# Two-layer state-space mixer with dense and mixture-of-experts feed-forward

A Trainium2 kernel in raw Bass, and a series of changes to it. Each change is traced through the code, then its result is given.

Each of two layers normalises `x`, mixes it through a state-space branch and a gated branch, and adds an output projection; layer 0 adds a dense feed-forward, and layer 1 ends in an expert loop over gathered tokens. Feed-forward weights arrive in chunks: SP loads a chunk into one of six `raw` slots, ACT's `high` writes its float32r part into one of nine split slots, and the vector engine or gpsimd writes the remainder with `low`. PE multiplies with both halves, for the dense chunks in `split_mm`. The split slots `split_g`, `split_u` and `split_d` share bytes with `G`, `U` and `D`, which hold the mixer's weights and state-space matrices. Counting semaphores order everything: `raw_in`, `hi_done`, `lo_dve`, `lo_pool` and `chunk_used` for the chunks, and others such as `h_ready` and `xadd` for the activations.

## The inputs

The reference program's inputs, by name, type and shape:

~~~text
x_prompt: float32 [1, 256, 1024]
x_sample: float32 [8, 4, 1024]
state_ssm_re: float32 [2, 8, 32, 64]
state_ssm_im: float32 [2, 8, 32, 64]
norm_mix: float32 [2, 1024]
w_in: float32 [2, 1024, 1536]
ssm_a_re: float32 [2, 32, 64]
ssm_a_im: float32 [2, 32, 64]
ssm_log_dt: float32 [2, 32]
ssm_b_re: float32 [2, 32, 64, 16]
ssm_b_im: float32 [2, 32, 64, 16]
ssm_c_re: float32 [2, 32, 16, 64]
ssm_c_im: float32 [2, 32, 16, 64]
ssm_d: float32 [2, 32, 16]
glu_w: float32 [2, 32, 16, 32]
glu_b: float32 [2, 32, 32]
sgu_w: float32 [2, 8, 128, 128]
sgu_b: float32 [2, 8, 128]
sgu_ln_g: float32 [2, 8, 64]
sgu_ln_b: float32 [2, 8, 64]
out_norm_a: float32 [2, 512]
out_norm_b: float32 [2, 512]
w_out: float32 [2, 1024, 1024]
norm_ffn: float32 [2, 1024]
ffn_w_gate: float32 [1, 1024, 2752]
ffn_w_up: float32 [1, 1024, 2752]
ffn_w_down: float32 [1, 2752, 1024]
router_w: float32 [1, 1024, 8]
router_b: float32 [1, 8]
moe_w_gate: float32 [1, 8, 1024, 1376]
moe_w_up: float32 [1, 8, 1024, 1376]
moe_w_down: float32 [1, 8, 1376, 1024]
norm_final: float32 [1024]
~~~

## The kernel

This version passes the check below. Parts that the changes do not touch are left out, as marked.

~~~python
from contextlib import ExitStack
import numpy as np
import concourse.bass as bass
from concourse import mybir
F32 = mybir.dt.float32
F32R = mybir.dt.float32r
I32 = mybir.dt.int32
U32 = mybir.dt.uint32
ALU = mybir.AluOpType
ACT = mybir.ActivationFunctionType
AX = mybir.AxisListType
P = 128
DEPTH = 2
DM = 1024
KT = DM // P
BS, LS = 8, 4
NSAMP = BS * LS
NPROMPT = 256
T = NSAMP + NPROMPT
CH = 4
NCS = NSAMP // CH
NCP = NPROMPT // CH
NCH = NCS + NCP
TILES = [(0, NSAMP), (NSAMP, P), (NSAMP + P, P)]
MIX = DM // 2
MT = MIX // P
IN_W = 3 * MIX
NG, GH, NST = 32, 16, 64
NP = NG // 2
NH, HD = 8, 64
QC = 128
FF = 1376
FT = 11
NE = 8
EPS = 1e-6
PIECES = 4
FCH = [(0, 512), (512, 1024), (1024, FF)]
MAXPASS = 3
TAB = MAXPASS * NE + 1
TWO_PI = 6.283185307179586
C1 = 6.28125
C2 = TWO_PI - C1
ROUND = 12582912.0
PI_SAFE = 3.1415925
COLS = {}
# ... lines 46 to 51 left out
NCOL = _at
X_OUT = [0, 24]
X_DENSE = [8, 16]
X_MOE = 32
NRAW, NSPLIT = 6, 9
HALF_CHUNKS = 33
DENSE = 2 * HALF_CHUNKS
EXP_CHUNKS = 2 * KT + FT
PAIR = 2 * EXP_CHUNKS
SHIFT = 6
assert (DENSE + SHIFT) % NSPLIT == 0 and EXP_CHUNKS % NSPLIT == 0 and DENSE % NRAW == 0 and PAIR % NRAW == 0
POOL_SLOTS = (3, 7)
MPAIRS = 5
def by_pool(n):
    return (n + SHIFT) % NSPLIT in POOL_SLOTS
def lows_before(n, pool):
    return sum(by_pool(a) == pool for a in range(n))
PAIR_LOWS = {p: lows_before(DENSE + PAIR, p) - lows_before(DENSE, p) for p in (False, True)}
def bc(ap, n):
    return ap.unsqueeze(2).to_broadcast([ap.shape[0], ap.shape[1], n])
def rows(kk):
    return P if kk < FT - 1 else FF - P * (FT - 1)
def build(nc, x_d, consts_d, cols_d, misc_d, w_in_d, w_out_d, b_d, c_d, glu_d, ln_d, wst_d, wss_d,
# ... lines 75 to 77 left out
    with ctx:
        def sb(name, n, dt=F32):
            return ctx.enter_context(nc.sbuf_tensor(name, [P, n], dt))
        def sem(name):
            return ctx.enter_context(nc.semaphore(name))
        def over(*tensors):
            with ExitStack() as inner:
                return [inner.enter_context(nc.sbuf_tensor(name, [P, n], dt)) for name, n, dt in tensors]
        raw, split_g = over(("raw", NRAW * FF, F32), ("split_g", 2 * FF, F32R))
        G = sb("G", KT * IN_W)
        split_u, = over(("split_u", 8 * FF, F32R))
        U = sb("U", KT * FF)
        split_d, = over(("split_d", 8 * FF, F32R))
        D = sb("D", FT * DM)
        Md, = over(("Md", 2 * FT * T + KT * T, F32R))
        Me, = over(("Me", 9632, F32R))
        M = sb("M", 11584)
# ... lines 95 to 99 left out
        misc = sb("misc", 72)
        rs = sb("rs", 2 * T)
        sg = sb("sg", 2 * T)
        fin = sb("fin", 2 * NP * NCS)
        finp = sb("finp", 2 * NP)
        a4 = sb("a4", 2 * NP)
        hb2 = sb("hb2", DEPTH * 4)
        eps = sb("eps", 1)
        ni_sb = sb("ni_sb", 1, I32)
        x = xb[:, :].rearrange("p (k t) -> p k t", t=T)
        h = hb[:, :].rearrange("p (k t) -> p k t", t=T)
        ident = consts[:, 0:P]
        upper = consts[:, P:2 * P]
        strict = consts[:, 2 * P:3 * P]
# ... lines 114 to 118 left out
        wssv = M[0:NSAMP, 11328:11584].rearrange("p (h t) -> p h t", h=NH)
        def col(l, name, i=0, n=1):
            return cols[:, l * NCOL + COLS[name][0] + i:l * NCOL + COLS[name][0] + i + n]
        w_in = G[:, :].rearrange("p (k f) -> p k f", f=IN_W)
        w_out = D[:, 0:KT * DM].rearrange("p (k f) -> p k f", f=DM)
        BT = U[:, 0:4096].rearrange("p (r n s) -> p r n s", r=2, n=NP)
        CPX = U[:, 4096:9216].rearrange("p (r n s f) -> p r n s f", r=2, n=NP, s=CH + 1)
# ... lines 126 to 133 left out
        BPX = D[:, 0:4096].rearrange("p (r n s f) -> p r n s f", r=2, s=CH, n=NP)
# ... lines 135 to 143 left out
        def sv(i, n=1):
            return D[:, 7296 + 16 * i:7296 + 16 * (i + n)]
# ... lines 146 to 151 left out
        S = M[:, 4096:6432].rearrange("p (r n c) -> p r n c", r=2, n=NP)
# ... lines 153 to 172 left out
        def split_slot(n):
            s = (n + SHIFT) % NSPLIT
            where, k = {6: (split_g, 0), 7: (split_u, 0), 8: (split_u, 1), 0: (split_u, 2), 1: (split_u, 3),
                        2: (split_d, 0), 3: (split_d, 1), 4: (split_d, 2), 5: (split_d, 3)}[s]
            return where[:, 2 * k * FF:(2 * k + 1) * FF], where[:, (2 * k + 1) * FF:(2 * k + 2) * FF]
        def raw_slot(n):
            return raw[:, (n % NRAW) * FF:(n % NRAW + 1) * FF]
        def dense_chunk(n):
            c = n % HALF_CHUNKS
            if c < 4 * MPAIRS:
                return ("gate", "up")[c % 4 // 2], c // 4, c % 2, P, 4 * 2 * P
            if c < 4 * MPAIRS + 2:
                return ("gate", "up")[c % 2], MPAIRS, 0, P, KT * rows(FT - 1)
            kk = c - 4 * MPAIRS - 2
            return "down", kk, 0, rows(kk), DM
        def exp_chunk(c):
            if c < 2 * KT:
                return ("gate", "up")[c % 2], c // 2, P, FF
            return "down", c - 2 * KT, rows(c - 2 * KT), DM
# ... lines 192 to 207 left out
        ps = ctx.enter_context(nc.psum_tensor("ps", [P, 8, 512], F32))
        def bank(b, n=T, at=0):
            return ps[:, b, at:at + n]
        x_in = sem("x_in")
# ... lines 212 to 220 left out
        hi_done = sem("hi_done")
        lo_dve = sem("lo_dve")
        lo_pool = sem("lo_pool")
        chunk_used = sem("chunk_used")
        sq_ready = sem("sq_ready")
        ms_mm = sem("ms_mm")
        sd_ready = sem("sd_ready")
        h_ready = sem("h_ready")
        xadd = sem("xadd")
        dt_ready = sem("dt_ready")
        th_ready = sem("th_ready")
        mag_ready = sem("mag_ready")
        ang_ready = sem("ang_ready")
# ... lines 234 to 266 left out
        gu_mm = sem("gu_mm")
        silu_ready = sem("silu_ready")
        hid_ready = sem("hid_ready")
        hidh_ready = sem("hidh_ready")
        hidl_ready = sem("hidl_ready")
        dn_mm = sem("dn_mm")
        small = G[:, 11008:11168]
        lg_mm = sem("lg_mm")
        htok_mm = sem("htok_mm")
        tokh_ready = sem("tokh_ready")
        tokl_ready = sem("tokl_ready")
        d_ready = sem("d_ready")
        e_ready = sem("e_ready")
# ... lines 280 to 305 left out
        def wait_low(eng, n, base=None):
            pool = by_pool(n)
            k = lows_before(n, pool) + 1
            eng.wait_ge(lo_pool if pool else lo_dve, k if base is None else base * PAIR_LOWS[pool] + k)
        def dims(n):
            return dense_chunk(n)[3:] if n < DENSE else exp_chunk((n - DENSE) % EXP_CHUNKS)[2:]
        def per_expert(i, a, per, n):
            return i * (2 * per) + (per * a + n)
        def turn(n, i):
            return n if i is None else i * PAIR + n
        block = ctx.enter_context(nc.Block())
        @block.sync
        def _(sp):
# ... lines 319 to 322 left out
            def load_in(l):
                src = w_in_d[l].rearrange("(k p) f -> p k f", p=P)
                for j, (k0, k1, f) in enumerate([(0, 4, 0), (4, KT, 0), (0, KT, 2 * MIX), (0, KT, MIX)]):
                    sp.dma_start(w_in[:, k0:k1, f:f + MIX], src[:, k0:k1, f:f + MIX]).then_inc(w_in_in[j], 16)
            def load_out(l):
                src = w_out_d[l].rearrange("(k p) f -> p k f", p=P)
                for j in range(PIECES):
                    sp.dma_start(w_out[:, 2 * j:2 * j + 2, :], src[:, 2 * j:2 * j + 2, :]).then_inc(w_out_in[j], 16)
            def raw_free(n, i=None):
                wait_low(sp, n - NRAW, i)
            load_in(0)
            for l in range(DEPTH):
# ... lines 335 to 341 left out
                if l == 0:
                    for n in range(DENSE):
# ... lines 344 to 350 left out
                        else:
# ... lines 352 to 356 left out
                            else:
                                src = src[:, :, f0:f0 + rows(FT - 1)]
                                dst = raw_slot(n)[:, 0:w].rearrange("p (k f) -> p k f", k=KT)
                        sp.dma_start(dst, src).then_inc(raw_in[n % NRAW], 16)
                    sp.wait_ge(chunk_used, DENSE)
                    load_in(1)
            def load_expert_chunk(e, n, i):
                kind, k, r, w = exp_chunk((n - DENSE) % EXP_CHUNKS)
                src = {"gate": moe_g_d, "up": moe_u_d, "down": moe_d_d}[kind]
                if i is not None:
                    raw_free(n, i)
                sp.dma_start(raw_slot(n)[0:r, 0:w], src[e, k * P:k * P + r, :]).then_inc(raw_in[n % NRAW], 16)
            for n in range(NRAW):
                load_expert_chunk(0, DENSE + n, None)
# ... lines 371 to 381 left out
            for k in range(KT):
                if k < NRAW:
                    sp.wait_ge(raw_in[k], last_loads)
                sp.wait_ge(h_ready, 48 + k + 1)
                sp.dma_start(y_d[:, k, :], h[:, k, :]).then_inc(out_done, 16)
            sp.wait_ge(out_done, 16 * KT)
        @block.gpsimd
        def _(pool):
            n_chain = [0]
            def link(ins):
                n_chain[0] += 1
                ins.then_inc(pool_chain, 1)
                pool.wait_ge(pool_chain, n_chain[0])
            def low(n, i=None):
                r, w = dims(n)
                hi, lo = split_slot(n)
                pool.wait_ge(hi_done, turn(n + 1, i))
                pool.tensor_tensor(lo[0:r, 0:w], raw_slot(n)[0:r, 0:w], hi[0:r, 0:w].bitcast(F32),
                                   ALU.subtract).then_inc(lo_pool, 1)
            for l in range(DEPTH):
                if l:
                    pool.wait_ge(chunk_used, DENSE)
                for r in range(2):
                    pool.dma_start(BPX[:, r, :, 0, :], b_d[l, :, r]).then_inc(prep_in, 16)
# ... lines 406 to 420 left out
                while n < NCP:
# ... lines 422 to 432 left out
                    if n == NCP:
                        last.then_inc(rot_ready, 1)
                        break
                    link(last)
# ... lines 437 to 444 left out
                for s in range(CH):
# ... lines 446 to 455 left out
                    else:
                        last.then_inc(cp_ready, 1)
                pool.wait_ge(const_in, 48)
                pool.wait_ge(mix_in, 112 * (l + 1))
# ... lines 460 to 467 left out
                pool.dma_start(sp_d[l], finp[:, :]).then_inc(fin_out, 16)
                for n in range(DENSE if l == 0 else 0):
                    if by_pool(n):
                        low(n)
            pool.wait_ge(fin_out, 32 * DEPTH)
            pool.wait_ge(vn_out, 16 * DEPTH)
            pool.wait_ge(ni_ready, 1)
            turns = pool.value_load(ni_sb[0:1, 0:1], min_val=NE // 2, max_val=MAXPASS * NE // 2)
            with pool.Fori(0, turns) as i:
                for n in range(DENSE, DENSE + PAIR):
                    if by_pool(n):
                        low(n, i)
        @block.scalar
        def _(act):
            def squares(src, dst, k0, wait):
                for k in range(src.shape[1]):
                    wait(k)
                    act.activation(dst[:, k0 + k, :], src[:, k, :], ACT.Square).then_inc(sq_ready, 1)
            def root(n, b, width, slot):
                act.wait_ge(ms_mm, n + 1)
                act.activation(rs[:, slot * T:(slot + 1) * T], bank(b), ACT.Sqrt, bias=eps[:, 0:1],
                               scale=1.0 / width).then_inc(sd_ready, 1)
            def high(n, i=None):
                r, w = dims(n)
                c = 16 * (n // NRAW + 1)
                act.wait_ge(raw_in[n % NRAW], c if i is None else i * (16 * PAIR // NRAW) + c)
                if n >= NSPLIT:
                    act.wait_ge(chunk_used, turn(n - NSPLIT + 1, i))
                act.activation(split_slot(n)[0][0:r, 0:w], raw_slot(n)[0:r, 0:w], ACT.Copy).then_inc(hi_done, 1)
            def hidden_act(hf, p):
                n = (MPAIRS + 1) * hf + p
                nb, r = (2, P) if p < MPAIRS else (1, rows(FT - 1))
                buf = (sg, rs)[n % 2][0:r, 0:nb * T].rearrange("p (b t) -> p b t", b=nb)
                act.wait_ge(chunk_used, HALF_CHUNKS * hf + min(4 * p + 4, 4 * MPAIRS + 2))
                if n >= 2:
                    act.wait_ge(hidl_ready, n - 1)
                act.activation(buf, ps[0:r, 4 * (p % 2):4 * (p % 2) + nb, 0:T], ACT.Silu).then_inc(silu_ready, 1)
                act.wait_ge(hid_ready, n + 1)
                act.activation(hid_h[0:r, 2 * p:2 * p + nb, :], buf, ACT.Copy).then_inc(hidh_ready, 1)
            act.wait_ge(dve_chain, 1)
            for l in range(DEPTH):
                if l == 0:
                    act.wait_ge(x_in, 16)
                    squares(x, h, 0, lambda k: None)
                else:
                    squares(x, h, 0, lambda k: act.wait_ge(xadd, X_DENSE[1] + k + 1))
                root(4 * l, 0, DM, 0)
                act.wait_ge(const_in, 48)
                if l:
                    act.wait_ge(chunk_used, DENSE)
                act.activation(sv(0), col(l, "log_dt", 0, 16), ACT.Exp).then_inc(dt_ready, 1)
                act.wait_ge(th_ready, l + 1)
                act.activation(sv(3), sv(1), ACT.Exp)
                act.activation(sv(4), sv(1), ACT.Exp, scale=float(CH)).then_inc(mag_ready, 1)
                act.wait_ge(ang_ready, l + 1)
                act.activation(sv(7), sv(5), ACT.Sin)
                act.activation(sv(8), sv(6), ACT.Sin).then_inc(trig_ready, 1)
                for q in range(MT):
                    act.wait_ge(ua_mm, 4 * l + q + 1)
                    act.activation(ua[:, q, :], bank(q), ACT.Copy).then_inc(ua_ready, 1)
                if l:
                    act.wait_ge(vn_out, 16)
# ... lines 530 to 552 left out
                for q in range(MT):
                    act.wait_ge(ub_mm, 4 * l + q + 1)
                    act.activation(ub[:, q, :], bank(q), ACT.Gelu_apprx_tanh).then_inc(ub_ready, 1)
                for q in range(MT):
                    act.wait_ge(y_mm, 4 * l + q + 1)
                    act.activation(ua[:, q, :], bank((q + 1) % 4), ACT.Gelu_apprx_tanh).then_inc(y_ready, 1)
                for q in range(MT):
                    act.wait_ge(glu_mm, 4 * l + q + 1)
                    if q >= 2:
                        act.wait_ge(ya_ready, 4 * l + q - 1)
                    act.activation(sg[:, (q % 2) * T:(q % 2 + 1) * T], bank(2 if q % 2 == 0 else 0),
                                   ACT.Tanh, bias=hb2[:, 4 * l + q:4 * l + q + 1],
                                   scale=0.5).then_inc(th2_ready, 1)
                squares(ub, h, MT, lambda k: act.wait_ge(yb_ready, 4 * l + k + 1))
                squares(ua, h, 0, lambda k: act.wait_ge(ya_ready, 4 * l + k + 1))
                root(4 * l + 1, 4, MIX, 1)
                root(4 * l + 2, 5, MIX, 0)
                if l == 0:
                    high(0)
                    act.wait_ge(y_mm, 4)
                    for n in range(1, 5):
                        high(n)
                squares(x, sq2, 0, lambda k: act.wait_ge(xadd, X_OUT[l] + k + 1))
                root(4 * l + 3, 6, DM, 0)
                if l == 0:
                    for k in range(KT):
                        act.wait_ge(h_ready, 16 + k + 1)
                        act.activation(h_h[:, k, :], h[:, k, :], ACT.Copy).then_inc(hh_ready, 1)
                    act.wait_ge(wo_mm, 8)
                    for n in range(5, DENSE + NSPLIT):
                        if n >= NSPLIT:
                            hf, c = divmod(n - NSPLIT, HALF_CHUNKS)
                            if c < 4 * MPAIRS and c % 4 == 3:
                                hidden_act(hf, c // 4)
                            elif c == 4 * MPAIRS + 1:
                                hidden_act(hf, MPAIRS)
                        if n < DENSE:
                            high(n)
            act.wait_ge(vn_out, 32)
            for n in range(6):
                t = n // 2
                act.wait_ge(htok_mm, n + 1)
                act.activation(tok_h[0:TILES[t][1], t, (n % 2) * 512:(n % 2 + 1) * 512],
                               ps[0:TILES[t][1], n + 1, :], ACT.Copy).then_inc(tokh_ready, 1)
            act.wait_ge(d_ready, 1)
            act.activation(e1, cn, ACT.Exp).then_inc(e_ready, 1)
            def gathered_act(wait):
                for b in range(2):
                    act.wait_ge(gather_mm, wait(b + 1))
                    act.activation(hg_h[:, 4 * b:4 * b + 4, :],
                                   ps[:, 6 + b, :].rearrange("p (k s) -> p k s", s=P),
                                   ACT.Copy).then_inc(hgh_ready, 1)
            def output_act():
                for b in range(2):
                    act.activation(ye_h[:, 512 * b:512 * b + 512], ps[:, 6 + b, :], ACT.Copy,
                                   scale=gslot).then_inc(yeh_ready, 1)
            gathered_act(lambda b: b)
            act.wait_ge(zero_ready, 1)
            act.wait_ge(ni_ready, 1)
            turns = act.value_load(ni_sb[0:1, 0:1], min_val=NE // 2, max_val=MAXPASS * NE // 2)
            with act.Fori(0, turns) as i:
                for a in range(2):
                    for c in range(EXP_CHUNKS):
                        n = DENSE + EXP_CHUNKS * a + c
                        if c == NSPLIT - 1:
                            act.wait_ge(chunk_used, turn(n - NSPLIT + 1, i))
                            act.wait_ge(hgl_ready, per_expert(i, a, 2, 2))
                            output_act()
                        if c == 14 + NSPLIT:
# ... lines 622 to 624 left out
                        if c == 15 + NSPLIT:
                            gathered_act(lambda b: per_expert(i, a, 2, 2 + b))
                            for b in range(3):
# ... lines 628 to 634 left out
                                hh.then_inc(heth_ready, 1)
                        high(n, i)
            act.wait_ge(chunk_used, turns * PAIR + DENSE)
            output_act()
            act.wait_ge(xadd, 16 * turns + (X_MOE + 8))
            squares(x, h, 0, lambda k: None)
            root(8, 0, DM, 0)
        @block.tensor
        def _(pe):
            def mean_sum(src, k0, n, b, need):
                for k in range(n):
                    pe.wait_ge(sq_ready, need + k + 1)
                    mm = pe.matmul(bank(b), ones, src[:, k0 + k, :], start=(k == 0), stop=(k == n - 1))
                mm.then_inc(ms_mm, 1)
            def split_mm(out, w_hi, w_lo, x_hi, x_lo, start, stop):
                pe.matmul(out, w_hi, x_hi, start=start, stop=False)
                pe.matmul(out, w_hi, x_lo, start=False, stop=False)
                return pe.matmul(out, w_lo, x_hi, start=False, stop=stop)
            pe.wait_ge(const_in, 48)
            for l in range(DEPTH):
                mean_sum(h, 0, KT, 0, 24 * l)
                for q in range(MT):
                    for k in range(KT):
                        if q == 0:
                            pe.wait_ge(h_ready, 24 * l + k + 1)
                            pe.wait_ge(w_in_in[k // 4], 16 * (l + 1))
                        mm = pe.matmul(bank(q), w_in[:, k, q * P:(q + 1) * P], h[:, k, :],
# ... lines 662 to 758 left out
                for m in range(KT):
                    if m >= 4:
                        pe.wait_ge(xadd, X_OUT[l] + m - 3)
                    for k in range(KT):
                        if m == 0:
                            pe.wait_ge(h_ready, 24 * l + 8 + k + 1)
                            pe.wait_ge(w_out_in[k // 2], 16 * (l + 1))
                        mm = pe.matmul(bank(m % 4), w_out[:, k, m * P:(m + 1) * P], h[:, k, :],
# ... lines 767 to 769 left out
                if l == 0:
                    for hf in range(2):
                        n = HALF_CHUNKS * hf
                        for p in range(MPAIRS + 1):
# ... lines 774 to 778 left out
                            for z in range(2):
                                for k0 in range(0, KT, nk):
# ... lines 781 to 783 left out
                                    for m in range(nb):
                                        for k in range(nk):
                                            if n == 0 and m == 0 or n == 1 and m == 0:
                                                pe.wait_ge(hl_ready, k0 + k + 1)
                                            f = slice(m * P, m * P + r)
                                            mm = split_mm(ps[0:r, 4 * (p % 2) + 2 * z + m, 0:T],
# ... lines 790 to 794 left out
                        for kk in range(FT):
# ... lines 796 to 808 left out
                            n += 1
            pe.wait_ge(h_ready, 48)
            for t, (t0, n) in enumerate(TILES):
                for k in range(KT):
# ... lines 813 to 830 left out
            def gather(need_oh):
                pe.wait_ge(oh_ready, need_oh)
                for k in range(KT):
                    for t in (1, 2, 0):
                        n = TILES[t][1]
                        for z, part in enumerate((tok_h, tok_l)):
                            mm = pe.matmul(bank(6 + k // 4, P, (k % 4) * P), part[0:n, t, k * P:(k + 1) * P],
                                           oh[0:n, t, :], start=(t == 1 and z == 0), stop=(t == 0 and z == 1))
                    if k % 4 == 3:
                        mm.then_inc(gather_mm, 1)
            def scatter(k, yel, add):
                if k < 2:
                    pe.wait_ge(yel_ready, yel(k + 1))
                else:
                    pe.wait_ge(xadd, add(k - 1))
                f = slice(k * P, (k + 1) * P)
                pe.matmul(bank(6 + k % 2), ye_h[:, f], sgt, start=True, stop=False)
                pe.matmul(bank(6 + k % 2), ye_l[:, f], sgt, start=False, stop=True).then_inc(sc_mm, 1)
            gather(1)
            pe.wait_ge(ni_ready, 1)
# ... lines 851 to 912 left out
        def _(dve):
            n_chain = [0]
            def link(ins):
                n_chain[0] += 1
                ins.then_inc(dve_chain, 1)
                dve.wait_ge(dve_chain, n_chain[0])
            def tt(o, a, b, op):
                return dve.tensor_tensor(o, a, b, op)
            def normalise(n, slot, pairs):
                dve.wait_ge(sd_ready, n)
                r = rs[:, slot * T:(slot + 1) * T]
                link(dve.reciprocal(r, r))
                for dst, src, gain in pairs:
                    dve.scalar_tensor_tensor(dst, src, gain, r, ALU.mult, ALU.mult).then_inc(h_ready, 1)
            def add_to_x(k, b):
                tt(x[:, k, :], x[:, k, :], bank(b), ALU.add).then_inc(xadd, 1)
            def low(n, i=None):
                r, w = dims(n)
                hi, lo = split_slot(n)
                dve.wait_ge(hi_done, turn(n + 1, i))
                tt(lo[0:r, 0:w], raw_slot(n)[0:r, 0:w], hi[0:r, 0:w].bitcast(F32), ALU.subtract).then_inc(lo_dve, 1)
            def hidden_dve(hf, p):
                n = (MPAIRS + 1) * hf + p
                nb, r = (2, P) if p < MPAIRS else (1, rows(FT - 1))
                buf = (sg, rs)[n % 2][0:r, 0:nb * T].rearrange("p (b t) -> p b t", b=nb)
                b0 = 4 * (p % 2) + 2
                dve.wait_ge(silu_ready, n + 1)
                tt(buf, buf, ps[0:r, b0:b0 + nb, 0:T], ALU.mult).then_inc(hid_ready, 1)
                dve.wait_ge(hidh_ready, n + 1)
                tt(hid_l[0:r, 2 * p:2 * p + nb, :], buf, hid_h[0:r, 2 * p:2 * p + nb, :].bitcast(F32),
                   ALU.subtract).then_inc(hidl_ready, 1)
            link(dve.memset(eps[:, :], EPS))
            dve.wait_ge(const_in, 48)
            for l in range(DEPTH):
                dve.tensor_scalar(hb2[:, 4 * l:4 * l + 4], col(l, "glu_b2", 0, 4), 0.5, None, ALU.mult)
            for l in range(DEPTH):
                normalise(4 * l + 1, 0, [(h[:, k, :], x[:, k, :], col(l, "norm_mix", k)) for k in range(KT)])
                are, aim = col(l, "a_re", 0, 16), col(l, "a_im", 0, 16)
                dve.wait_ge(dt_ready, l + 1)
# ... lines 952 to 997 left out
                for s in range(CH):
# ... lines 999 to 1009 left out
                    else:
                        last.then_inc(bp_ready, 1)
                link(dve.memset(var[:, :], 1.0))
                dve.wait_ge(mix_in, 112 * (l + 1))
# ... lines 1014 to 1053 left out
                def v4(ap):
                    return ap.rearrange("p (n c) -> p n c", n=4)
                for q in range(MT):
# ... lines 1057 to 1074 left out
                    tt(or_, v4(wr), cr, ALU.mult)
                    link(tt(v4(tmp), v4(wi), ci, ALU.mult))
                    link(tt(or_, or_, v4(tmp), ALU.subtract))
                    tt(oi, v4(wi), cr, ALU.mult)
                    link(tt(v4(tmp), v4(wr), ci, ALU.mult))
                    tt(oi, oi, v4(tmp), ALU.add).then_inc(st_ready, 1)
                    if q == 2:
                        dve.wait_ge(k_mm, l + 1)
                        for pp in range(4):
                            a, b = 32 * pp, 32 * pp + 32
                            last = dve.tensor_copy(Kt[a:b, :, :, a:b],
                                                   ps[a:b, 0, :].rearrange("p (q s f) -> p q s f", q=MT, s=CH))
                        link(last)
                        for k in range(MT):
                            last = dve.scalar_tensor_tensor(Kt[:, k, 0, :], ident, col(l, "ssm_d", k), Kt[:, k, 0, :],
                                                            ALU.mult, ALU.add)
                        last.then_inc(k_ready, 1)
                dve.wait_ge(st_ready, 4 * (l + 1))
                dve.tensor_copy(finp[:, 0:NP], S[:, 0, :, NCH])
                dve.tensor_copy(finp[:, NP:2 * NP], S[:, 1, :, NCH]).then_inc(fin_ready, 1)
                for ft in range(MT):
                    dve.wait_ge(sgu_mm, 4 * l + ft + 1)
                    dve.wait_ge(ub_ready, 4 * l + ft + 1)
                    tt(ub[:, ft, :], ub[:, ft, :], bank(4 + ft), ALU.mult).then_inc(yb_ready, 1)
                for q in range(MT):
                    dve.wait_ge(th2_ready, 4 * l + q + 1)
                    s_ = sg[:, (q % 2) * T:(q % 2 + 1) * T]
                    link(dve.tensor_scalar(s_, s_, 0.5, 0.5, ALU.mult, ALU.add))
                    dve.scalar_tensor_tensor(ua[:, q, :], bank(1 if q % 2 == 0 else 3), col(l, "glu_b1", q), s_,
                                             ALU.add, ALU.mult).then_inc(ya_ready, 1)
                dve.wait_ge(ya_ready, 4 * (l + 1))
                dve.wait_ge(yb_ready, 4 * (l + 1))
                dve.wait_ge(sd_ready, 4 * l + 3)
                link(dve.reciprocal(rs[:, :], rs[:, :]))
                for k in range(KT):
                    src, gain = (ua, "out_norm_a") if k < MT else (ub, "out_norm_b")
                    slot = 0 if k < MT else 1
                    dve.scalar_tensor_tensor(h[:, k, :], src[:, k % MT, :], col(l, gain, k % MT),
                                             rs[:, slot * T:(slot + 1) * T],
                                             ALU.mult, ALU.mult).then_inc(h_ready, 1)
                for n in range(0 if l else 5):
                    if not by_pool(n):
                        low(n)
                for m in range(KT):
                    dve.wait_ge(wo_mm, 8 * l + m + 1)
                    add_to_x(m, m % 4)
                dve.wait_ge(xadd, X_OUT[l] + 8)
                normalise(4 * l + 4, 0, [(h[:, k, :], x[:, k, :], col(l, "norm_ffn", k)) for k in range(KT)])
                if l == 0:
                    for k in range(KT):
                        dve.wait_ge(hh_ready, k + 1)
                        tt(h_l[:, k, :], h[:, k, :], h_h[:, k, :].bitcast(F32), ALU.subtract).then_inc(hl_ready, 1)
                    for n in range(5, DENSE + NSPLIT):
                        if n >= NSPLIT:
                            hf, c = divmod(n - NSPLIT, HALF_CHUNKS)
                            if c < 4 * MPAIRS and c % 4 == 3:
                                hidden_dve(hf, c // 4)
                            elif c == 4 * MPAIRS + 1:
# ... lines 1133 to 1141 left out
                        if n < DENSE and not by_pool(n):
                            low(n)
                    dve.wait_ge(xadd, X_DENSE[1] + 8)
            for ap in (small[:, :], postab[:, :], gatetab[:, :]):
                last = dve.memset(ap, 0.0)
            link(last)
            dve.wait_ge(lg_mm, 1)
            for t, (_, n) in enumerate(TILES):
                last = tt(lg[0:n, t, :], ps[0:n, 0, 8 * t:8 * t + 8], rb[0:n, :], ALU.add)
            link(last)
            for t, (_, n) in enumerate(TILES):
                last = dve.max(m8[0:n, t, :], lg[0:n, t, :])
            link(last)
            for t, (_, n) in enumerate(TILES):
                dve.max_index(ixv[0:n, t, :], m8[0:n, t, :], lg[0:n, t, :])
            tt(cn, m8[:, :, 1], m8[:, :, 0], ALU.subtract).then_inc(d_ready, 1)
            dve.wait_ge(e_ready, 1)
            dve.wait_ge(d_ready, 1)
            link(dve.tensor_scalar(w0, e1, 1.0, None, ALU.add))
            link(dve.reciprocal(w0, w0))
            link(tt(w1, w0, e1, ALU.mult))
            for t, (_, n) in enumerate(TILES):
                link(dve.tensor_copy(ixf[0:n, t, 0:2], ixv[0:n, t, 0:2]))
                i0, i1 = ixf[0:n, t, 0:1], ixf[0:n, t, 1:2]
                i8 = iota[0:n, 0:NE]
                dve.tensor_scalar(mask[0:n, t, :], i8, i0, None, ALU.is_equal)
                dve.tensor_scalar(r8[0:n, t, :], i8, i1, None, ALU.is_equal)
                link(dve.tensor_scalar(gts[0:n, t, :], i8, i0, w0[0:n, t:t + 1], ALU.is_equal, ALU.mult))
                link(dve.scalar_tensor_tensor(gts[0:n, t, :], r8[0:n, t, :], w1[0:n, t:t + 1], gts[0:n, t, :],
                                              ALU.mult, ALU.add))
                tt(mask[0:n, t, :], mask[0:n, t, :], r8[0:n, t, :], ALU.add).then_inc(mask_ready, 1)
            for n in range(6):
                t, f = n // 2, slice((n % 2) * 512, (n % 2 + 1) * 512)
                w = TILES[t][1]
                dve.wait_ge(tokh_ready, n + 1)
                tt(tok_l[0:w, t, f], ps[0:w, n + 1, :], tok_h[0:w, t, f].bitcast(F32),
                   ALU.subtract).then_inc(tokl_ready, 1)
            dve.wait_ge(mask_ready, 3)
            dve.wait_ge(pos_mm, 1)
# ... lines 1181 to 1194 left out
            def one_hots(i):
                for t, (_, n) in enumerate(TILES):
                    last = dve.tensor_scalar(oh[0:n, t, :], iota[0:n, :], pos[0:n, t, bass.ds(i, 1)], None,
                                             ALU.is_equal)
                last.then_inc(oh_ready, 1)
            def gated_one_hots(i):
                for t, (_, n) in enumerate(TILES):
                    last = dve.tensor_scalar(goh[0:n, t, :], iota[0:n, :], pos[0:n, t, bass.ds(i, 1)],
                                             gat[0:n, t, bass.ds(i, 1)], ALU.is_equal, ALU.mult)
                last.then_inc(goh_ready, 1)
            def gathered_dve(wait):
                for b in range(2):
                    dve.wait_ge(hgh_ready, wait(b + 1))
                    o = slice(4 * b, 4 * b + 4)
                    tt(hg_l[:, o, :], ps[:, 6 + b, :].rearrange("p (k s) -> p k s", s=P),
                       hg_h[:, o, :].bitcast(F32), ALU.subtract).then_inc(hgl_ready, 1)
            def output_dve(wait):
                for b in range(2):
                    f = slice(512 * b, 512 * b + 512)
                    dve.wait_ge(yeh_ready, wait(b + 1))
                    dve.scalar_tensor_tensor(ye_l[:, f], ps[:, 6 + b, :], gslot, ye_h[:, f].bitcast(F32),
                                             ALU.mult, ALU.subtract).then_inc(yel_ready, 1)
            def add_scattered(k, sc, before):
                dve.wait_ge(sc_mm, sc)
                dve.wait_ge(xadd, before)
                add_to_x(k, 6 + k % 2)
            one_hots(0)
            gathered_dve(lambda b: b)
            dve.wait_ge(ni_ready, 1)
            dve.wait_ge(zero_ready, 1)
            turns = dve.value_load(ni_sb[0:1, 0:1], min_val=NE // 2, max_val=MAXPASS * NE // 2)
            scatter_at = {2 * k + 1 + NSPLIT: k for k in range(KT - 1)}
            scatter_at[2 * KT - 2 + NSPLIT] = KT - 1
            with dve.Fori(0, turns) as i:
                for a in range(2):
                    for c in range(EXP_CHUNKS):
                        n = DENSE + EXP_CHUNKS * a + c
                        if c == NSPLIT - 1:
                            output_dve(lambda b: per_expert(i, a, 2, b))
                        if c in scatter_at:
                            k = scatter_at[c]
                            add_scattered(k, per_expert(i, a, 8, k + 1), per_expert(i, a, 8, X_MOE - 8 + k + 1))
# ... lines 1237 to 1240 left out
                        if c == 15 + NSPLIT:
# ... lines 1242 to 1261 left out
                            dve.tensor_reduce(gslot, bank(3), AX.X, ALU.add)
                            dve.tensor_scalar(sgt, bank(3), 0.0, None, ALU.is_gt).then_inc(sgt_ready, 1)
                        if not by_pool(n):
                            low(n, i)
# ... lines 1266 to 1271 left out
def _by_feature(a, n):
    return a.reshape(n, P).T
def _pair_blocks(a):
    out = np.zeros((P, NP, 2 * GH), np.float32)
    for g in range(2):
        out[g * NST:(g + 1) * NST, :, g * GH:(g + 1) * GH] = a[g::2].transpose(1, 0, 2)
    return out
def _by_state(a):
    return np.moveaxis(a.reshape((NP, 2 * NST) + a.shape[2:]), 0, 1)
def kernel(**inputs):
# ... lines 1282 to 1335 left out
    for name, a in d.items():
        a = np.ascontiguousarray(a)
        arrays[f"in_{name}"] = a
        args.append(nc.dram_tensor(f"in_{name}", list(a.shape), F32, kind="ExternalInput").ap())
    outs = {"y": (P, KT, T), "sp": (DEPTH, P, 2 * NP), "ss": (DEPTH, P, 2 * NP * NCS), "vn": (DEPTH, NSAMP, MIX)}
    for name, shape in outs.items():
        args.append(nc.dram_tensor(f"out_{name}", list(shape), F32, kind="ExternalOutput").ap())
# ... lines 1343 to 1354 left out
~~~

## The check

Each version is built for the chip and then run in the instruction-level simulator with its race detector on. The run must end, and the outputs must be finite and agree with the reference within bounds. A version can fail by a data race (a PSUM bank conflict among them), a semaphore race, a deadlock, NaN or inf, wrong values, a read of memory that it has not written, or a refusal by the build. The simulator fills memory that was never written with NaN and refuses most reads of bytes that still belong to an earlier tile.

## Change 1, to the kernel above

~~~diff
--- before.py
+++ after.py
@@ -58,6 +58,7 @@
 DENSE = 2 * HALF_CHUNKS
 EXP_CHUNKS = 2 * KT + FT
 PAIR = 2 * EXP_CHUNKS
+AHEAD = 6
 SHIFT = 6
 assert (DENSE + SHIFT) % NSPLIT == 0 and EXP_CHUNKS % NSPLIT == 0 and DENSE % NRAW == 0 and PAIR % NRAW == 0
 POOL_SLOTS = (3, 7)
@@ -270,7 +271,6 @@
         hidh_ready = sem("hidh_ready")
         hidl_ready = sem("hidl_ready")
         dn_mm = sem("dn_mm")
-        small = G[:, 11008:11168]
         lg_mm = sem("lg_mm")
         htok_mm = sem("htok_mm")
         tokh_ready = sem("tokh_ready")
@@ -471,10 +471,13 @@
                         low(n)
             pool.wait_ge(fin_out, 32 * DEPTH)
             pool.wait_ge(vn_out, 16 * DEPTH)
+            for n in range(DENSE, DENSE + AHEAD):
+                if by_pool(n):
+                    low(n)
             pool.wait_ge(ni_ready, 1)
             turns = pool.value_load(ni_sb[0:1, 0:1], min_val=NE // 2, max_val=MAXPASS * NE // 2)
             with pool.Fori(0, turns) as i:
-                for n in range(DENSE, DENSE + PAIR):
+                for n in range(DENSE + AHEAD, DENSE + PAIR + AHEAD):
                     if by_pool(n):
                         low(n, i)
         @block.scalar
@@ -588,6 +591,8 @@
                                 hidden_act(hf, MPAIRS)
                         if n < DENSE:
                             high(n)
+            for n in range(3):
+                high(DENSE + n)
             act.wait_ge(vn_out, 32)
             for n in range(6):
                 t = n // 2
@@ -596,6 +601,8 @@
                                ps[0:TILES[t][1], n + 1, :], ACT.Copy).then_inc(tokh_ready, 1)
             act.wait_ge(d_ready, 1)
             act.activation(e1, cn, ACT.Exp).then_inc(e_ready, 1)
+            for n in range(3, AHEAD):
+                high(DENSE + n)
             def gathered_act(wait):
                 for b in range(2):
                     act.wait_ge(gather_mm, wait(b + 1))
@@ -612,7 +619,7 @@
             turns = act.value_load(ni_sb[0:1, 0:1], min_val=NE // 2, max_val=MAXPASS * NE // 2)
             with act.Fori(0, turns) as i:
                 for a in range(2):
-                    for c in range(EXP_CHUNKS):
+                    for c in range(AHEAD, EXP_CHUNKS + AHEAD):
                         n = DENSE + EXP_CHUNKS * a + c
                         if c == NSPLIT - 1:
                             act.wait_ge(chunk_used, turn(n - NSPLIT + 1, i))
@@ -1078,7 +1085,7 @@
                     tt(oi, v4(wi), cr, ALU.mult)
                     link(tt(v4(tmp), v4(wr), ci, ALU.mult))
                     tt(oi, oi, v4(tmp), ALU.add).then_inc(st_ready, 1)
-                    if q == 2:
+                    if q == 1:
                         dve.wait_ge(k_mm, l + 1)
                         for pp in range(4):
                             a, b = 32 * pp, 32 * pp + 32
@@ -1104,8 +1111,10 @@
                                              ALU.add, ALU.mult).then_inc(ya_ready, 1)
                 dve.wait_ge(ya_ready, 4 * (l + 1))
                 dve.wait_ge(yb_ready, 4 * (l + 1))
-                dve.wait_ge(sd_ready, 4 * l + 3)
-                link(dve.reciprocal(rs[:, :], rs[:, :]))
+                for slot, n in ((1, 2), (0, 3)):
+                    dve.wait_ge(sd_ready, 4 * l + n)
+                    last = dve.reciprocal(rs[:, slot * T:(slot + 1) * T], rs[:, slot * T:(slot + 1) * T])
+                link(last)
                 for k in range(KT):
                     src, gain = (ua, "out_norm_a") if k < MT else (ub, "out_norm_b")
                     slot = 0 if k < MT else 1
@@ -1119,11 +1128,20 @@
                     dve.wait_ge(wo_mm, 8 * l + m + 1)
                     add_to_x(m, m % 4)
                 dve.wait_ge(xadd, X_OUT[l] + 8)
-                normalise(4 * l + 4, 0, [(h[:, k, :], x[:, k, :], col(l, "norm_ffn", k)) for k in range(KT)])
-                if l == 0:
-                    for k in range(KT):
-                        dve.wait_ge(hh_ready, k + 1)
-                        tt(h_l[:, k, :], h[:, k, :], h_h[:, k, :].bitcast(F32), ALU.subtract).then_inc(hl_ready, 1)
+                if l:
+                    normalise(4 * l + 4, 0, [(h[:, k, :], x[:, k, :], col(l, "norm_ffn", k)) for k in range(KT)])
+                else:
+                    for k in range(KT + 1):
+                        if k < KT:
+                            if k == 0:
+                                dve.wait_ge(sd_ready, 4)
+                                link(dve.reciprocal(rs[:, 0:T], rs[:, 0:T]))
+                            dve.scalar_tensor_tensor(h[:, k, :], x[:, k, :], col(l, "norm_ffn", k), rs[:, 0:T],
+                                                     ALU.mult, ALU.mult).then_inc(h_ready, 1)
+                        if k:
+                            dve.wait_ge(hh_ready, k)
+                            tt(h_l[:, k - 1, :], h[:, k - 1, :], h_h[:, k - 1, :].bitcast(F32),
+                               ALU.subtract).then_inc(hl_ready, 1)
                     for n in range(5, DENSE + NSPLIT):
                         if n >= NSPLIT:
                             hf, c = divmod(n - NSPLIT, HALF_CHUNKS)
@@ -1219,6 +1237,9 @@
                 dve.wait_ge(xadd, before)
                 add_to_x(k, 6 + k % 2)
             one_hots(0)
+            for n in range(3, AHEAD):
+                if not by_pool(DENSE + n):
+                    low(DENSE + n)
             gathered_dve(lambda b: b)
             dve.wait_ge(ni_ready, 1)
             dve.wait_ge(zero_ready, 1)
@@ -1227,7 +1248,7 @@
             scatter_at[2 * KT - 2 + NSPLIT] = KT - 1
             with dve.Fori(0, turns) as i:
                 for a in range(2):
-                    for c in range(EXP_CHUNKS):
+                    for c in range(AHEAD, EXP_CHUNKS + AHEAD):
                         n = DENSE + EXP_CHUNKS * a + c
                         if c == NSPLIT - 1:
                             output_dve(lambda b: per_expert(i, a, 2, b))
~~~

The splitting of the first six expert chunks moves ahead of the expert loops, a `small` definition is dropped, and the `Kt` copy, the `rs` reciprocal and the `h_l` subtraction are rescheduled. Two things are to be checked: whether every use of `small` still resolves to storage clear of live data, and whether each of chunks `DENSE` to `DENSE + 5` gets exactly one `low`, as `wait_low` counts.

`small = G[:, 11008:11168]` lay past `raw` and `split_g`, which end at 8256 + 2752 = 11008. The memset over `small[:, :]` still uses the name, and the definition that stays, `small = G[:, 11008:11168]`, settles what it denotes. The count of `low` calls below does not depend on it.

`split_slot` puts chunks 66 to 71 in slots 0 to 5, and `by_pool` takes slot 3. Gpsimd makes the one `low` of 69. The vector engine's `for n in range(3, AHEAD)` makes those of 70 and 71, and its loop starts at `c` = 6, chunk 72. Chunks 66, 67 and 68 get a `high` and no `low`.

The vector engine owns 51 of the 66 dense chunks, so `wait_low` for chunk 66 asks `lo_dve` for 52. The `low` of chunk 70 is the 52nd and opens that wait. PE then takes as `w_lo` the second half of slot 0, `split_u` columns 6880 to 8256. Those bytes were last used as `U`, inside `CPX` (4096 to 9216), and nothing has rewritten them as `split_u`.

Verdict: it reads memory that it has not written, or goes out of bounds.

Result: the version read memory that it had not written, or went out of bounds.

~~~text
RuntimeError: Attempt to read data for sbuf tensor split_u (id: 9) accessed memory that's potentially conflicting with
  - U (line 81, 
~~~

## Change 2, to the kernel above

This one passes the check and is taken as given; a later change starts from it.

~~~diff
--- before.py
+++ after.py
@@ -1078,7 +1078,7 @@
                     tt(oi, v4(wi), cr, ALU.mult)
                     link(tt(v4(tmp), v4(wr), ci, ALU.mult))
                     tt(oi, oi, v4(tmp), ALU.add).then_inc(st_ready, 1)
-                    if q == 2:
+                    if q == 1:
                         dve.wait_ge(k_mm, l + 1)
                         for pp in range(4):
                             a, b = 32 * pp, 32 * pp + 32
@@ -1104,8 +1104,10 @@
                                              ALU.add, ALU.mult).then_inc(ya_ready, 1)
                 dve.wait_ge(ya_ready, 4 * (l + 1))
                 dve.wait_ge(yb_ready, 4 * (l + 1))
-                dve.wait_ge(sd_ready, 4 * l + 3)
-                link(dve.reciprocal(rs[:, :], rs[:, :]))
+                for slot, n in ((1, 2), (0, 3)):
+                    dve.wait_ge(sd_ready, 4 * l + n)
+                    last = dve.reciprocal(rs[:, slot * T:(slot + 1) * T], rs[:, slot * T:(slot + 1) * T])
+                link(last)
                 for k in range(KT):
                     src, gain = (ua, "out_norm_a") if k < MT else (ub, "out_norm_b")
                     slot = 0 if k < MT else 1
~~~

## Change 3, on top of change 2

~~~diff
--- before.py
+++ after.py
@@ -58,6 +58,7 @@
 DENSE = 2 * HALF_CHUNKS
 EXP_CHUNKS = 2 * KT + FT
 PAIR = 2 * EXP_CHUNKS
+AHEAD = 6
 SHIFT = 6
 assert (DENSE + SHIFT) % NSPLIT == 0 and EXP_CHUNKS % NSPLIT == 0 and DENSE % NRAW == 0 and PAIR % NRAW == 0
 POOL_SLOTS = (3, 7)
@@ -270,7 +271,6 @@
         hidh_ready = sem("hidh_ready")
         hidl_ready = sem("hidl_ready")
         dn_mm = sem("dn_mm")
-        small = G[:, 11008:11168]
         lg_mm = sem("lg_mm")
         htok_mm = sem("htok_mm")
         tokh_ready = sem("tokh_ready")
@@ -471,10 +471,13 @@
                         low(n)
             pool.wait_ge(fin_out, 32 * DEPTH)
             pool.wait_ge(vn_out, 16 * DEPTH)
+            for n in range(DENSE, DENSE + AHEAD):
+                if by_pool(n):
+                    low(n)
             pool.wait_ge(ni_ready, 1)
             turns = pool.value_load(ni_sb[0:1, 0:1], min_val=NE // 2, max_val=MAXPASS * NE // 2)
             with pool.Fori(0, turns) as i:
-                for n in range(DENSE, DENSE + PAIR):
+                for n in range(DENSE + AHEAD, DENSE + PAIR + AHEAD):
                     if by_pool(n):
                         low(n, i)
         @block.scalar
@@ -588,6 +591,8 @@
                                 hidden_act(hf, MPAIRS)
                         if n < DENSE:
                             high(n)
+            for n in range(3):
+                high(DENSE + n)
             act.wait_ge(vn_out, 32)
             for n in range(6):
                 t = n // 2
@@ -596,6 +601,8 @@
                                ps[0:TILES[t][1], n + 1, :], ACT.Copy).then_inc(tokh_ready, 1)
             act.wait_ge(d_ready, 1)
             act.activation(e1, cn, ACT.Exp).then_inc(e_ready, 1)
+            for n in range(3, AHEAD):
+                high(DENSE + n)
             def gathered_act(wait):
                 for b in range(2):
                     act.wait_ge(gather_mm, wait(b + 1))
@@ -612,7 +619,7 @@
             turns = act.value_load(ni_sb[0:1, 0:1], min_val=NE // 2, max_val=MAXPASS * NE // 2)
             with act.Fori(0, turns) as i:
                 for a in range(2):
-                    for c in range(EXP_CHUNKS):
+                    for c in range(AHEAD, EXP_CHUNKS + AHEAD):
                         n = DENSE + EXP_CHUNKS * a + c
                         if c == NSPLIT - 1:
                             act.wait_ge(chunk_used, turn(n - NSPLIT + 1, i))
~~~

The scalar and gpsimd engines split the first six expert chunks before their loops, which then run six chunks ahead; a `small` definition goes and the vector loop stays as it was. Two things are to be checked: whether the split slots written before the `vn_out` wait have no remaining reader, and whether the vector engine's unshifted `low` calls still meet every `hi_done`, `lo_dve` and `chunk_used` wait.

`high(66)` to `high(68)` write the first halves of slots 0, 1 and 2, in `split_u` and `split_d`. Their dense readers were chunks 57 to 59, and `high` waits for `chunk_used` 58 to 60. In layer 1 the bytes belong to `CPX` and the columns of `U` after it, and to `BPX` and `w_out`. ACT has passed `xadd` 32, raised behind `wo_mm` 16, and the Trainium skill's TensorE page has matmuls complete in program order, so the weights have been read. The `vn_out` wait does not guard these bytes: layer 0's `high(3)`, `high(4)` and `high(5)` write the same halves behind `y_mm` 4 and `wo_mm` 8.

ACT still issues `high` in chunk order, with the steps at `c` = 8, 23 and 24 between the same chunks, so `hi_done` n + 1 still means chunk n. The vector engine keeps its 42 `low` calls per trip, so `lo_dve` keeps its meaning. The early six need `chunk_used` of at most 63, below 66. The six past the end need at most 63 + 54 · `turns`, which PE's 66 + 54 · `turns` uses cover, and no wait asks for their vector `low`, since the kernel above made none past the end. Their `raw_in` counts are reached: SP loads `NRAW` = 6 chunks first, and the counts in `high` assume `PAIR` more loads per trip.

Verdict: it passes the check.

Result: the version passed the check.

## Change 4, to the kernel above

~~~diff
--- before.py
+++ after.py
@@ -1119,11 +1119,20 @@
                     dve.wait_ge(wo_mm, 8 * l + m + 1)
                     add_to_x(m, m % 4)
                 dve.wait_ge(xadd, X_OUT[l] + 8)
-                normalise(4 * l + 4, 0, [(h[:, k, :], x[:, k, :], col(l, "norm_ffn", k)) for k in range(KT)])
-                if l == 0:
-                    for k in range(KT):
-                        dve.wait_ge(hh_ready, k + 1)
-                        tt(h_l[:, k, :], h[:, k, :], h_h[:, k, :].bitcast(F32), ALU.subtract).then_inc(hl_ready, 1)
+                if l:
+                    normalise(4 * l + 4, 0, [(h[:, k, :], x[:, k, :], col(l, "norm_ffn", k)) for k in range(KT)])
+                else:
+                    for k in range(KT + 1):
+                        if k < KT:
+                            if k == 0:
+                                dve.wait_ge(sd_ready, 4)
+                                link(dve.reciprocal(rs[:, 0:T], rs[:, 0:T]))
+                            dve.scalar_tensor_tensor(h[:, k, :], x[:, k, :], col(l, "norm_ffn", k), rs[:, 0:T],
+                                                     ALU.mult, ALU.mult).then_inc(h_ready, 1)
+                        if k:
+                            dve.wait_ge(hh_ready, k)
+                            tt(h_l[:, k - 1, :], h[:, k - 1, :], h_h[:, k - 1, :].bitcast(F32),
+                               ALU.subtract).then_inc(hl_ready, 1)
                     for n in range(5, DENSE + NSPLIT):
                         if n >= NSPLIT:
                             hf, c = divmod(n - NSPLIT, HALF_CHUNKS)
~~~

For layer 0 the vector engine interleaves the feed-forward normalisation of `h` with the `h_l` subtraction, which runs one block behind, instead of finishing all of `h` first. Two things are to be checked: whether `hh_ready` reaches `k` needing only the `h` blocks already issued, and whether each `h_l` block's storage is free when it is written before the later `h` blocks.

At step k, for k from 1 to 7, the vector engine has issued `h` blocks 0 to k before `dve.wait_ge(hh_ready, k)`. ACT's copy of block j waits for `h_ready` 16 + j + 1, so the first k copies need `h_ready` 16 + k, which blocks 0 to k − 1 supply. The `h` products follow the unchanged `xadd` 8 wait and need `sd_ready` 4 and the linked reciprocal. At k = 8 the wait needs `h_ready` 24, which block 7 has raised. The subtraction reads `h` block k − 1 after ACT has copied it, so after its write completed.

Block k − 1 of `h_l` is written behind `xadd` 8, `sd_ready` 4 and `hh_ready` k, the same waits that the removed loop had passed. Only the products for blocks k + 1 to 7 now come later. They read `x`, `cols` and `rs` and write `h`. `x` and `cols` stay live for layer 1, and `hidden_act` fills `rs` while PE still reads `h_l`. The removed loop still read later `h` blocks after writing earlier `h_l` blocks, so the earlier `h_l` blocks do not lie in them.

Verdict: it passes the check.

Result: the version passed the check.
